# A change to a kernel

A Trainium2 kernel in raw Bass. Each change is traced through the code before it is run; then its result is given, and at the end why.

## The inputs

From the reference program:

~~~python
D_MODEL = 1024
BATCH = 1
SEQ = 256
DEPTH = 2
N_HEADS = 16
HEAD_DIM = D_MODEL // N_HEADS
ATTN_W = N_HEADS * HEAD_DIM
DIL_PAIRS = ((128, 1), (512, 4), (2048, 16))
N_DIL = len(DIL_PAIRS)
BLOCK = 128
KV_RANK = 256
N_IDX_HEADS = 8
IDX_DIM = 64
TOPK_MAX = 256
N_MEM = 256
N_CROSS_HEADS = 4
CROSS_HEAD_DIM = 64
CROSS_WIDTH = N_CROSS_HEADS * CROSS_HEAD_DIM
REL_BUCKETS = 32
REL_MAX_DIST = 2048
D_FF_DENSE = 2816
N_EXPERTS = 8
TOP_K_EXPERTS = 2
D_FF_EXPERT = 3584
RMS_EPS = 1e-6
NEG_INF = -1e30
A_IN = N_DIL * ATTN_W + 2 * ATTN_W + CROSS_WIDTH
B_IN = ATTN_W + KV_RANK + N_IDX_HEADS * IDX_DIM + IDX_DIM + N_IDX_HEADS + CROSS_WIDTH
OUT_IN = ATTN_W + CROSS_WIDTH
N_EVEN = (DEPTH + 1) // 2
N_ODD = DEPTH // 2
kernel_name = "hybrid_dilated_dsa_moe_decoder"
_drawn_inputs = setup_inputs
def setup_inputs(seed: int = 0) -> dict:
    key = jax.random.key(seed)
    ks = iter(jax.random.split(key, 32))
    nrm = lambda shape, fan_in: jax.random.normal(next(ks), shape, jnp.float32) * (fan_in ** -0.5)
    gain = lambda shape: 1.0 + 0.02 * jax.random.normal(next(ks), shape, jnp.float32)
    D = D_MODEL
    return {
        "x": jax.random.normal(next(ks), (BATCH, SEQ, D), jnp.float32),
        "mem": jax.random.normal(next(ks), (BATCH, N_MEM, D), jnp.float32),
        "rel_bias": 0.2 * jax.random.normal(next(ks), (REL_BUCKETS, N_HEADS), jnp.float32),
        "mem_norm": gain((D,)),
        "final_norm": gain((D,)),
        "mixer_norm": gain((DEPTH, D)),
        "ffn_norm": gain((DEPTH, D)),
        "w_mem_kv": nrm((DEPTH, D, 2 * CROSS_WIDTH), D),
        "w_out": nrm((DEPTH, OUT_IN, D), OUT_IN),
        "even_w_in": nrm((N_EVEN, D, A_IN), D),
        "even_w_gate": nrm((N_EVEN, D, D_FF_DENSE), D),
        "even_w_up": nrm((N_EVEN, D, D_FF_DENSE), D),
        "even_w_down": nrm((N_EVEN, D_FF_DENSE, D), D_FF_DENSE),
        "odd_w_in": nrm((N_ODD, D, B_IN), D),
        "odd_kv_norm": gain((N_ODD, KV_RANK)),
        "odd_w_uk": nrm((N_ODD, KV_RANK, N_HEADS, HEAD_DIM), KV_RANK),
        "odd_w_uv": nrm((N_ODD, KV_RANK, N_HEADS, HEAD_DIM), KV_RANK),
        "odd_w_router": nrm((N_ODD, D, N_EXPERTS), D),
        "odd_w_gate": nrm((N_ODD, N_EXPERTS, D, D_FF_EXPERT), D),
        "odd_w_up": nrm((N_ODD, N_EXPERTS, D, D_FF_EXPERT), D),
        "odd_w_down": nrm((N_ODD, N_EXPERTS, D_FF_EXPERT, D), D_FF_EXPERT),
    }
def setup_inputs(seed=0):
    import zlib
    import numpy as np
    out = dict(_drawn_inputs(seed))
    spreads = {}
    factors = {'mem_norm': 4.842, 'final_norm': 2.879, 'odd_kv_norm': 3.261}
    for name, (base, spread) in spreads.items():
        noise = np.random.default_rng([zlib.crc32(name.encode()), seed]).standard_normal(out[name].shape)
        drawn = base * np.exp(spread * noise) if base else spread * noise
        out[name] = __import__('jax').numpy.asarray(drawn.astype(out[name].dtype))
    for name, factor in factors.items():
        out[name] = (out[name] * factor).astype(out[name].dtype)
    return out
~~~

## The kernel

This version passes the check below. Parts that the changes do not touch are left out, as marked.

~~~python
import math
from contextlib import ExitStack
import numpy as np
import concourse.bass as bass
from concourse import mybir
F32 = mybir.dt.float32
F32R = mybir.dt.float32r
I32 = mybir.dt.int32
U32 = mybir.dt.uint32
ALU = mybir.AluOpType
ACT = mybir.ActivationFunctionType
P = 128
D = 1024
DC = D // P
SEQ = 256
TT = SEQ // P
HEADS, HD = 16, 64
PAIRS = HEADS // 2
XPAIRS = 2
NPAIR = PAIRS + XPAIRS
SCALE = HD ** -0.5
# ... lines 22 to 24 left out
NBR = 3
# ... lines 26 to 34 left out
FE = 3584
FT = 512
# ... lines 37 to 42 left out
UNIT = 1024
# ... lines 44 to 47 left out
COPIES = 32
CAUSAL = P + SEQ
C_ID, C_MASK, C_TRI, C_ONES, C_IOTA, C_HOT = 0, 128, 1152, 1280, 1408, 1536
# ... lines 51 to 60 left out
    row, col = np.arange(P)[:, None], np.arange(P)[None, :]
# ... lines 62 to 73 left out
ORDER = [("gate", 0), ("up", 0)]
# ... lines 75 to 80 left out
FFN = [("gate", 0), ("up", 0)]
# ... lines 82 to 86 left out
class Units:
    def __init__(self):
        self.slot, self.previous, self.loads, self.at = [], [], [], {}
        last, loaded = [None] * SLOTS, [0] * SLOTS
        def add(key, slot, loads=1):
# ... lines 92 to 114 left out
U = Units()
# ... lines 116 to 123 left out
class Pair:
    def __init__(self, l, idx, par, span=None):
        self.l, self.idx, self.par = l, idx, par
# ... lines 127 to 129 left out
        self.cross = gs[0] >= PAIRS
        self.nbr = 1 if self.cross or l else NBR
        self.kind = "cross" if self.cross else ("even", "odd")[l]
# ... lines 133 to 141 left out
    def bank(self, m):
        full = (NBR + 2, 3)[self.l]
        g = self.gs[0]
        return 3 + ((full * g if g <= PAIRS else full * PAIRS + g - PAIRS) + m) % 2
def pair_at(l, g):
    return Pair(l, g // 2, g % 2)
def steps(l, engine, one):
    last = PAIRS // 2 - 3
    span = range(0, last + 1)
    with engine.Fori(0, last + 1) as i:
        for par in range(2):
            now = Pair(l, i, par, span)
            nxt = Pair(l, i + (par + 1) // 2, (par + 1) % 2, [k + (par + 1) // 2 for k in span])
            aft = Pair(l, i + 1, par, [k + 1 for k in span])
            one(now, nxt, aft)
    for g in range(2 * (last + 1), NPAIR):
        one(pair_at(l, g), *(pair_at(l, h) if h < NPAIR else None for h in (g + 1, g + 2)))
def build(nc, x, mem, rel_bias, gains, final_norm, consts, w_mem_kv, w_out, even_w_in, even_w_gate,
          even_w_up, even_w_down, odd_w_in, odd_w_uk, odd_w_uv, odd_w_router, odd_w_gate, odd_w_up,
          odd_w_down, out):
    scratch = nc.dram_tensor("bias_rows", [COPIES, HEADS, 384], F32, kind="Internal").ap()
# ... lines 163 to 177 left out
    Q_X = (NBR + 2) * D
    O_C, O_QI = D, D + RANK
    O_KI = O_QI + IDX_HEADS * HD
    O_WI = O_KI + HD
    O_X = O_WI + IDX_HEADS
    with ExitStack() as ctx:
        def sb(name, shape, dt=F32):
            return ctx.enter_context(nc.sbuf_tensor(name, shape, dt))
        def sem(name):
            return ctx.enter_context(nc.semaphore(name))
        ps = ctx.enter_context(nc.psum_tensor("ps", [P, 8, 512], F32))
        big = sb("big", [P, RING * HALF])
        raw = [big[:, s * UNIT:(s + 1) * UNIT] for s in range(SLOTS)]
        bmp = big[:, 6144:9216].rearrange("p (r h b s) -> p r h b s", r=2, h=2, b=NBR)
        bias = big[:, 9216:13312].rearrange("p (h s) -> p h s", h=HEADS)
        ring = [big[:, s * HALF:(s + 1) * HALF] for s in range(RING)]
        w_hi = sb("w_hi", [P, SLOTS, UNIT], F32R)
        w_lo = sb("w_lo", [P, SLOTS, UNIT], F32R)
        X = sb("X", [P, TT, D])
        XH = sb("XH", [P, TT, D])
        h_hi = sb("h_hi", [P, DC, SEQ], F32R)
        h_lo = sb("h_lo", [P, DC, SEQ], F32R)
        m_hi = sb("m_hi", [P, NPAIR, SEQ], F32R)
        m_lo = sb("m_lo", [P, NPAIR, SEQ], F32R)
        con = sb("con", [P, C_N])
        gn = sb("gn", [P, G_N])
        relb = sb("relb", [BUCKETS, HEADS])
        z = sb("z", [P, NBR * CAUSAL])
        pr = sb("pr", [P, NBR * CAUSAL])
        tmp = sb("tmp", [P, CAUSAL])
        pn = sb("pn", [P, 512])
        pts = sb("pts", [P, 512])
        qT = sb("qT", [P, 2, NBR, SEQ])
        kT = sb("kT", [P, 2, SEQ])
        vT = sb("vT", [P, SEQ])
        vN = sb("vN", [P, TT, P])
# ... lines 214 to 221 stand in the diff
        rt = selm
        itab = sb("itab", [P, 4], I32)
        uidx = sb("uidx", [P, TT, 8], U32)
        nar = vT[0:8, :]
        ebuf = qT[0:HEADS, :, :, :].rearrange("h r b n -> h (r b n)")[:, 0:384]
        ident = con[:, C_ID:C_ID + P]
# ... lines 228 to 233 left out
        nmx, den, rden = (small[:, i:i + 4].rearrange("p (r t) -> p r t", r=2) for i in (8, 48, 52))
# ... lines 235 to 242 left out
        esg, eh = qT[:, 0, 0:2, :].rearrange("p b n -> p (b n)"), pts[:, :]
# ... lines 244 to 248 left out
        fin_gain = qiT[:, :, :].rearrange("p c n -> p (c n)")
        Sg = pn[:, 0:256].rearrange("p (t s) -> p t s", t=TT)
        SG = pn[:, 256:512].rearrange("p (t s) -> p t s", t=TT)
        SGT = kiT[:, :]
# ... lines 253 to 263 left out
        tabf = rt[:, 256:260]
        s_x, s_con, s_mem, s_rel = map(sem, ("x_in", "consts_in", "mem_in", "rel_in"))
        s_e, s_eb, s_scrw, s_bias, s_bm = map(sem, ("rel_rows", "rel_rows_sb", "rows_out", "bias_in", "bias_masked"))
        s_ss, s_ms, s_sd, s_rstd, s_xh, s_ntr, s_nhi, s_nlo = map(
            sem, ("sum_squares", "mean_square", "root", "rstd", "normalised", "norm_turned", "norm_hi", "norm_lo"))
        s_xr, s_row0 = map(sem, ("residual_added", "row_tile0_complete"))
# ... lines 270 to 276 stand in the diff
        s_wi, s_qie, s_wie = map(sem, ("idx_weights_turned", "idx_qk_sb", "idx_weights_sb"))
        s_cch, s_ctr, s_chi, s_clo, s_isc, s_rl, s_acc, s_sel, s_tk = map(
            sem, ("latent_chain", "latent_turned", "latent_hi", "latent_lo", "idx_scores", "idx_relu", "idx_added",
                  "keys_chosen", "topk_chain"))
        s_cnt, s_nar, s_lg, s_ex2, s_rch, s_sl, s_rank, s_tab = map(
            sem, ("counts_read", "narrow_sb", "logits", "gate_exp", "route_chain", "chosen", "ranked", "passes_known"))
# ... lines 283 to 286 left out
            sem, ("silu_done", "hidden", "hidden_turned", "hidden_hi", "hidden_lo", "y_out", "combined", "x_added"))
        s_fin, s_out, s_fgin = map(sem, ("final", "stored", "final_gain_in"))
        NORM_MEM, NORM_MIX0, NORM_FFN0, NORM_MIX1, NORM_FFN1, NORM_END = range(6)
        GCOL = (G_MEM, G_MIX0, G_FFN0, G_MIX1, G_FFN1)
        XR = {NORM_MIX0: 0, NORM_FFN0: 2, NORM_MIX1: 4, NORM_FFN1: 6}
        def views(pair, hh):
# ... lines 293 to 307 stand in the diff
            return (ps[:, 2:4, :], ps[:, 4:8:3, :])[t]
        def width(pair, m):
            return RC * P if pair.kind == "odd" and m > 0 else UNIT
        def ring_slot(i):
            return (i + 3) % RING
        def outs(split_unit, now, place):
            if isinstance(now.g, int):
                nexts = [("out", now.l, ch) for ch in range(NPAIR)] + [("ffn", n) for n in range(4 if now.l == 0 else 0)]
                first, count = {(7, 3): (0, 3), (8, 1): (3, 1), (8, 3): (4, 1), (9, 0): (5, 1), (9, 1): (6, 1),
                                (9, 2): (7, 1), (9, 3): (8, 2 + 4 * (now.l == 0))}.get((now.g, place), (0, 0))
                for key in nexts[first:first + count]:
                    split_unit(0, 0, [U.at[key]])
        block = ctx.enter_context(nc.Block())
        @block.sync
        def _(sp):
            def load(i, first, units, src, n=UNIT):
                prev = [U.previous[u] for u in units]
                if prev[0] is not None:
                    sp.wait_ge(s_lo, along(i, first, [p + 1 for p in prev]))
                slot = U.slot[units[0]]
                dst = raw[slot][:, 0:n].rearrange("p (c n) -> p c n", c=src.shape[1])
                sp.dma_start(dst, src).then_inc(s_raw[slot], 16)
            def mat(pair, m):
                l, g = pair.l, pair.g
                if pair.cross:
                    col = (Q_X, O_X)[l] + (g - PAIRS) * P
                    return w_in[l][:, :, col:col + P]
                if l == 0:
                    return w_in[0][:, :, bass.ds(m * D + g * P, P)]
                return (w_in[1], w_uk, w_uv)[m][:, :, bass.ds(g * P, P)]
# ... lines 338 to 340 left out
            def stream_loads(l):
                span = range(1, PAIRS // 2)
                load_pair(pair_at(l, 0))
                load_pair(pair_at(l, 1))
                with sp.Fori(1, PAIRS // 2) as i:
                    for par in range(2):
                        load_pair(Pair(l, i, par, span))
                for g in range(PAIRS, NPAIR):
                    load_pair(pair_at(l, g))
# ... lines 350 to 361 left out
            def ffn_load(i, first, ns):
                kind, c0 = FFN[ns[0]]
                c = along(i, first, [FFN[n][1] for n in ns])
                src = ffn_w[kind][:, bass.ds(c, 1), :] if kind == "down" else ffn_w[kind][:, :, bass.ds(c * P, P)]
                load(i, first, [U.at[("ffn", n)] for n in ns], src)
# ... lines 367 to 376 left out
            for half in range(2):
                dst = raw[U.slot[u]].rearrange("p (c n) -> p c n", c=DC)[:, :, half * HD:(half + 1) * HD]
                sp.dma_start(dst, w_in[1][:, :, O_KI:O_KI + HD]).then_inc(s_raw[U.slot[u]], 16)
# ... lines 380 to 385 left out
            def half_load(i, e):
                (kind, j), h = ORDER[i // 2], i % 2
                if kind == "down":
                    src = expert_w[kind][:, bass.ds(e * (FE // P) + 4 * j + 2 * h, 2), :]
                else:
                    src = expert_w[kind][:, bass.ds(e * DC + 4 * h, 4), j * FT:(j + 1) * FT]
                s = ring_slot(i)
                dst = ring[s].rearrange("p (c n) -> p c n", c=src.shape[1])
                sp.dma_start(dst, src).then_inc(s_ring[s], 16)
# ... lines 395 to 397 left out
            sp.wait_ge(s_at[1]["scores_read"], 2 * PAIRS + 1)
# ... lines 399 to 407 left out
            sp.dma_start(fin_gain, bass.AP(final_norm.tensor, 0, [[0, P], [1, D]])).then_inc(s_fgin, 16)
# ... lines 409 to 424 left out
        def _(pool):
            pool.wait_ge(s_eb, 1)
            src = ebuf.rearrange("h (o j) -> h o j", o=1).broadcast_to([HEADS, COPIES, 384])
            pool.dma_start(scratch.rearrange("p h j -> h p j"), src).then_inc(s_scrw, 16)
            pool.wait_ge(s_scrw, 16)
            for p0 in range(0, P, COPIES):
                skew = bass.AP(scratch.tensor, P - 1 - p0, [[HEADS * 384 - 1, COPIES], [384, HEADS], [1, 256]])
                pool.dma_start(bias[p0:p0 + COPIES, :, :], skew).then_inc(s_bias, 16)
            pool.wait_ge(s_bias, 16 * (P // COPIES))
            pool.wait_ge(s_con, 32)
            def mask_pair(g, par, first):
                if not first:
                    pool.wait_ge(s_at[0]["scores_read"], 2 * g - 1)
                for b in range(NBR):
                    m = con[:, C_MASK + b * 256:C_MASK + (b + 1) * 256].rearrange("p (o s) -> p o s", o=1)
                    nc.gpsimd.tensor_tensor(bmp[:, par, :, b, :], bias[:, bass.ds(2 * g, 2), :],
                                            m.broadcast_to([P, 2, 256]), ALU.add).then_inc(s_bm, 1)
            mask_pair(0, 0, True)
            mask_pair(1, 1, True)
            with pool.Fori(1, PAIRS // 2) as i:
                for par in range(2):
                    mask_pair(2 * i + par, par, False)
        @block.tensor
        def _(pe):
            mm, tr = nc.tensor.matmul, nc.tensor.transpose
            def mm3(dst, a, b, start, stop, **kw):
                mm(dst, a[0], b[0], start=start, stop=False, **kw)
                mm(dst, a[0], b[1], start=False, stop=False, **kw)
                return mm(dst, a[1], b[0], start=False, stop=stop, **kw)
            def split(i, first, units, c, n=UNIT):
                pe.wait_ge(s_lo, along(i, first, [u + 1 for u in units]))
# ... lines 456 to 459 left out
            A_ = slice(None)
            HS, MS, CS = (h_hi, h_lo), (m_hi, m_lo), (c_hi, c_lo)
            def tok(t):
                return slice(t * P, (t + 1) * P)
            def norm_turn(k):
                for c in range(DC):
                    if DC * k + c >= 4:
                        pe.wait_ge(s_nlo, DC * k + c - 3)
                    for t in range(TT):
                        if c == 0:
                            pe.wait_ge(s_xh, TT * k + t + 1)
                        last = tr(norm_bank(c)[:, tok(t)], XH[:, t, c * P:(c + 1) * P], ident)
                    last.then_inc(s_ntr, 1)
            def product(dst, w, src, kc, norm=None):
                for c in range(kc):
                    if norm is not None:
                        pe.wait_ge(s_nlo, DC * norm + c + 1)
                    last = mm3(dst, part(w, A_, c, A_), part(src, A_, c, A_), c == 0, c == kc - 1)
                last.then_inc(s_used, 1)
            def project(pair, m, norm=None):
                S = s_at[pair.l]
# ... lines 481 to 486 stand in the diff
                w = split(pair.idx, pair.span[0], pair.unit(m), kc, width(pair, m))
                product(ps[:, pair.bank(m), 0:SEQ], w, src, kc, norm)
            def turn_values(pair):
# ... lines 490 to 517 stand in the diff
            def mix(pair, hh):
                S = s_at[pair.l]
# ... lines 520 to 527 stand in the diff
                mm(o[:, 0:SEQ], v[:, 0, :], pts[:, 0:SEQ], start=True, stop=False)
                if pair.cross:
                    last = mm(o[:, 0:SEQ], v[:, 1, :], pts[:, SEQ:2 * SEQ], start=False, stop=True)
                else:
                    last = mm(o[:, P:SEQ], v[:, 1, :], pts[:, SEQ:SEQ + P], start=False, stop=True)
                last.then_inc(S["mixed"], 1)
            def out_unit(l, ch):
                if ch == 0:
                    pe.wait_ge(s_at[l]["evacuated"], pair_at(l, NPAIR - 1).before() + 1)
                pe.wait_ge(s_at[l]["mix_lo"], ch + 2)
                w = split(0, 0, [U.at[("out", l, ch)]], 1)
                for t in range(TT):
                    for hf in range(2):
                        last = mm3(out_banks(t)[:, hf, :], part(MS, A_, ch, tok(t)),
                                   part(w, A_, 0, slice(hf * 512, (hf + 1) * 512)), ch == 0, ch == NPAIR - 1,
# ... lines 543 to 545 left out
                last.then_inc(s_used, 1)
            def step(now, nxt, aft):
                l = now.l
                def p(*ms):
                    for m in ms:
                        if nxt is None:
# ... lines 552 to 580 stand in the diff
                pe.sem_inc(s_at[l]["mixed"], 1)
                pe.sem_inc(s_at[l]["probs_turned"], 1)
                first = pair_at(l, 0)
                for m in range(first.mats):
# ... lines 585 to 591 stand in the diff
            pe.wait_ge(s_con, 32)
            pe.wait_ge(s_rel, 16)
            mm(ps[0:HEADS, 2, 0:384], relb[:, :], con[0:BUCKETS, C_HOT:C_HOT + 384], start=True, stop=True).then_inc(s_e, 1)
            norm_turn(NORM_MEM)
            for n in range(8):
                w = split(0, 0, [U.at[("mem", n)]], DC)
# ... lines 598 to 600 left out
                if n % 4 >= 2:
# ... lines 602 to 605 left out
                    for t in range(TT):
                        last = tr(ps[:, 7, tok(t)], vT[:, tok(t)], ident)
# ... lines 608 to 615 left out
            def ffn_unit(i, first, ns, start=False, stop=False, norm=None):
                kind, c0 = FFN[ns[0]]
                c = along(i, first, [FFN[n][1] for n in ns])
                w = split(i, first, [U.at[("ffn", n)] for n in ns], 1 if kind == "down" else DC)
                par = c0 % 2
                if kind == "down":
                    pe.wait_ge(s_fa, c + 1)
                    for t in range(TT):
                        for hf in range(2):
                            last = mm3(ps[:, 2 * t + hf, :], part((f_hi, f_lo), A_, par, tok(t)),
                                       part(w, A_, 0, slice(hf * 512, (hf + 1) * 512)), start, stop, skip_group_check=True)
# ... lines 627 to 632 left out
                product(ps[:, (4 if kind == "gate" else 6) + par, 0:SEQ], w, HS, DC, norm)
            ffn_unit(0, 0, [0], norm=NORM_FFN0)
# ... lines 635 to 646 left out
            def narrow(u, sb_count):
# ... lines 648 to 650 left out
                for t in range(TT):
                    last = tr(ps[:, 7, 256 + t * 8:256 + (t + 1) * 8], nar[:, tok(t)], ident[0:8, 0:8])
# ... lines 653 to 665 left out
            for h in range(IDX_HEADS):
# ... lines 667 to 673 left out
                mm(ps[:, h % 2, P:CAUSAL], qiT[r, h // 2, P:SEQ], kiT[r, :], start=True, stop=True).then_inc(s_isc, 1)
# ... lines 675 to 694 left out
            mm(ps[:, 6, 16:24], ones, sel[:, 1, :], start=False, stop=True).then_inc(s_rank, 1)
# ... lines 696 to 711 left out
            def expert_unit(u, p):
# ... lines 713 to 723 left out
                else:
                    if q == 0:
                        pe.wait_ge(s_silu if kind == "gate" else s_h, NT * p + j + 1)
# ... lines 727 to 740 left out
            with pe.Fori(0, n_pass) as p:
                pe.wait_ge(s_glo, p + 1)
                for u in range(PASS_UNITS):
                    kind, j = ORDER[u // 4]
                    if u % 4 == 0:
# ... lines 746 to 751 left out
                        if kind == "down" and j == NT - 2:
                            gather(p + 1)
                            pe.wait_ge(s_SG, p + 1)
                            for t in range(TT):
                                last = tr(ps[:, 7, tok(t)], SG[:, t, :], ident)
                            last.then_inc(s_sgt, 1)
                        if kind == "down" and j == NT - 1:
# ... lines 759 to 762 left out
        def _(act):
            A = nc.scalar.activation
            def hi(i, first, units, n=UNIT):
                slot = U.slot[units[0]]
                act.wait_ge(s_raw[slot], along(i, first, [16 * U.loads[u] for u in units]))
                prev = [U.previous[u] for u in units]
                if prev[0] is not None:
                    act.wait_ge(s_used, along(i, first, [p + 1 for p in prev]))
                nc.scalar.copy(w_hi[:, slot, 0:n], raw[slot][:, 0:n]).then_inc(s_hi, 1)
            def hi_mat(pair, m):
                if pair is not None and m < pair.mats:
                    hi(pair.idx, pair.span[0], pair.unit(m), width(pair, m))
            def norm_stats(k):
                src = XH if k == NORM_MEM else X
                if k == NORM_MEM:
                    act.wait_ge(s_mem, 16)
                elif k == NORM_MIX0:
# ... lines 780 to 785 left out
                for t in range(TT):
                    if k in XR and XR[k]:
                        act.wait_ge(s_xr, XR[k] - TT + t + 1)
                    last = A((z, pr)[t][:, 0:D], src[:, t, :], ACT.Square, accum_out=ss[:, t:t + 1])
# ... lines 790 to 792 left out
            def norm_hi(k):
                act.wait_ge(s_con, 32)
                dst = m_hi if k == NORM_MEM else h_hi
                for c in range(DC):
                    act.wait_ge(s_ntr, DC * k + c + 1)
                    A(dst[:, c, :], norm_bank(c), ACT.Copy,
                      scale=gn[:, GCOL[k] + c:GCOL[k] + c + 1]).then_inc(s_nhi, 1)
            def evac(pair, m):
                S = s_at[pair.l]
                if pair is None or m >= pair.mats:
                    return
                act.wait_ge(s_used, along(pair.idx, pair.span[0], [u + 1 for u in pair.unit(m)]))
                if not (isinstance(pair.g, int) and pair.g < 2):
                    act.wait_ge(S["mixed"], 2 * pair.g - 1)
                if not pair.cross and m == pair.nbr + 1 and not (isinstance(pair.g, int) and pair.g < 1):
                    act.wait_ge(S["turned_v"], pair.g)
                dst = qT[:, pair.par, m, :] if m < pair.nbr else kT[:, pair.par, :] if m == pair.nbr else vT[:, :]
                nc.scalar.copy(dst, ps[:, pair.bank(m), 0:SEQ]).then_inc(S["evacuated"], 1)
# ... lines 811 to 816 stand in the diff
                last.then_inc(S["exp"], 1)
            def probsT(pair, hh):
                S = s_at[pair.l]
                act.wait_ge(S["probs_turned"], 2 * pair.g + hh + 2)
                act.wait_ge(S["mixed"], 2 * pair.g + hh + 1)
                n = 512 if pair.cross else CAUSAL
                nc.scalar.copy(pts[:, 0:n], ps[:, 5, 0:n]).then_inc(S["probsT"], 1)
            def step(now, nxt, aft):
                S = s_at[now.l]
# ... lines 826 to 861 stand in the diff
                outs(hi, now, 3)
            def stream(l, done):
                act.sem_inc(s_at[l]["probsT"], 1)
                a, b = pair_at(l, 0), pair_at(l, 1)
                for m in range(done, a.mats):
# ... lines 867 to 873 left out
            nc.scalar.copy(ebuf, ps[0:HEADS, 2, 0:384]).then_inc(s_eb, 1)
            hi(0, 0, [U.at[("mem", 0)]])
            norm_hi(NORM_MEM)
            for n in range(1, SLOTS):
                hi(0, 0, [U.at[("mem", n)]])
            norm_stats(NORM_MIX0)
            for n in range(8):
                act.wait_ge(s_used, U.at[("mem", n)] + 1)
                q = 2 * (n // 4) + n % 2
                if n % 4 < 2:
                    nc.scalar.copy(kx[:, q, :], ps[:, 3 + n % 2, 0:SEQ]).then_inc(s_me, 1)
                else:
                    if q:
                        act.wait_ge(s_mvt, q)
                    nc.scalar.copy(vT[:, :], ps[:, 3 + n % 2, 0:SEQ]).then_inc(s_me, 1)
                    if n == 7:
                        hi_mat(pair_at(0, 0), 1)
                        hi_mat(pair_at(0, 0), 2)
                    act.wait_ge(s_mvt, q + 1)
                    nc.scalar.copy(vx[:, q, :, :].rearrange("p t n -> p (t n)"), ps[:, 7, 0:SEQ]).then_inc(s_mv, 1)
                if n + SLOTS < 8:
                    hi(0, 0, [U.at[("mem", n + SLOTS)]])
                if n == 3:
                    norm_hi(NORM_MIX0)
                if n == 6:
                    hi_mat(pair_at(0, 0), 0)
# ... lines 900 to 902 left out
            for n in range(4, SLOTS):
                hi(0, 0, [U.at[("ffn", n)]])
            norm_hi(NORM_FFN0)
            def silu(i, first, ns):
# ... lines 907 to 909 left out
                c = along(i, first, [FFN[n][1] for n in ns])
                act.wait_ge(s_used, along(i, first, [U.at[("ffn", n)] + 1 for n in ns]))
# ... lines 912 to 916 left out
            for n in range(8):
                silu(0, 0, [n])
                hi(0, 0, [after_unit(n)])
# ... lines 920 to 934 left out
            def narrow_out(u, count):
                act.wait_ge(s_used, u + 1)
                nc.scalar.copy(nar, ps[0:8, 7, 0:SEQ]).then_inc(s_nar, 1)
            act.wait_ge(s_used, U.at[("idx", IDX_KEY)] + 1)
            nc.scalar.copy(kiT[:, :], ps[:, 2, 0:SEQ])
            for j in range(2):
                act.wait_ge(s_used, U.at[("idx", IDX_Q + 2 * j + 1)] + 1)
                nc.scalar.copy(qiT[:, 2 * j:2 * j + 2, :].rearrange("p a n -> p (a n)"), ps[:, 3 + j, :]).then_inc(s_qie, 1)
            narrow_out(U.at[("idx", IDX_W)], 1)
            for h in range(IDX_HEADS):
# ... lines 945 to 947 left out
                A(rl[:, h % 2, :], ps[:, h % 2, 0:CAUSAL], ACT.Relu, scale=HD ** -0.5).then_inc(s_rl, 1)
# ... lines 949 to 965 left out
            def expert_hi(u, p, before=None):
# ... lines 967 to 970 left out
                nc.scalar.copy(w_hi[:, slot, :], ring[s][:, (u % 2) * UNIT:(u % 2 + 1) * UNIT]).then_inc(s_hi, 1)
# ... lines 972 to 982 left out
            def hidden_hi(j, p):
                act.wait_ge(s_ht, NT * p + j + 1)
                nc.scalar.copy(e_hi.rearrange("p k n -> p (k n)"), ps[:, 4, :]).then_inc(s_ehi, 1)
            def y_out(need):
                act.wait_ge(s_used, need)
                nc.scalar.copy(ysb, ps[:, 2:4, :].rearrange("p k n -> p (k n)")).then_inc(s_y, 1)
# ... lines 989 to 992 left out
            with act.Fori(0, n_pass) as p:
                for u in range(PASS_UNITS):
# ... lines 995 to 997 left out
                    if v >= 0 and v % 4 == 3:
                        kind, j = ORDER[v // 4]
                        if kind == "gate":
# ... lines 1001 to 1005 left out
                    if v == LAST_TOKENS:
                        gathered(p + 1)
                        act.wait_ge(s_sgt, p + 1)
                        nc.scalar.copy(SGT, ps[:, 7, 0:256]).then_inc(s_sgte, 1)
# ... lines 1010 to 1014 left out
        def _(dve):
            V = nc.vector
            def rest(dst, src, lead):
                return V.tensor_tensor(dst, src, lead.bitcast(F32), ALU.subtract)
            def lo(i, first, units, n=UNIT):
                slot = U.slot[units[0]]
                dve.wait_ge(s_hi, along(i, first, [u + 1 for u in units]))
                rest(w_lo[:, slot, 0:n], raw[slot][:, 0:n], w_hi[:, slot, 0:n]).then_inc(s_lo, 1)
            def lo_mat(pair, m):
                if pair is not None and m < pair.mats:
                    lo(pair.idx, pair.span[0], pair.unit(m), width(pair, m))
            def rest_scaled(dst, src, gain, lead):
                return V.scalar_tensor_tensor(out=dst, in0=src, scalar=gain, in1=lead.bitcast(F32),
                                              op0=ALU.mult, op1=ALU.subtract)
            def norm_rows(k):
                src = XH if k == NORM_MEM else X
                dve.wait_ge(s_ss, k + 1)
                V.tensor_scalar(ms, ss, 1.0 / D, EPS, ALU.mult, ALU.add).then_inc(s_ms, 1)
# ... lines 1033 to 1036 left out
                    dve.wait_ge(s_ntr, DC)
                for t in range(TT):
                    V.tensor_scalar(XH[:, t, :], src[:, t, :], rstd[:, t:t + 1], None, ALU.mult).then_inc(s_xh, 1)
            def norm_lo(k):
                hi_, lo_ = (m_hi, m_lo) if k == NORM_MEM else (h_hi, h_lo)
                for c in range(DC):
# ... lines 1043 to 1073 stand in the diff
                zv, pv, n0 = views(pair, hh)
                dve.wait_ge(S["exp"], n + 1)
                V.reciprocal(rden[:, hh, :], den[:, hh, :]).then_inc(S["dve_rden"], 1)
                src = pv[:, 0, :]
                if pair.nbr == NBR:
                    V.tensor_tensor(tmp[:, :], pv[:, 0, :], pv[:, 1, :], ALU.add).then_inc(S["added"], 1)
                    dve.wait_ge(S["added"], n + 1)
                    V.tensor_tensor(tmp[:, :], tmp[:, :], pv[:, 2, :], ALU.add).then_inc(S["summed"], 1)
                    dve.wait_ge(S["summed"], n + 1)
                    src = tmp[:, :]
                dve.wait_ge(S["dve_rden"], n + 1)
                dve.wait_ge(S["probs_turned"], n + 1)
                for t, (a, b) in enumerate(((0, n0), (n0, n0 + SEQ))):
                    last = V.tensor_scalar(pn[:, a:b], src[:, a:b], rden[:, hh, t:t + 1], None, ALU.mult)
# ... lines 1088 to 1105 stand in the diff
                    lo_mat(aft, 1)
# ... lines 1107 to 1113 stand in the diff
                outs(lo, now, 3)
            def stream(l):
                dve.sem_inc(s_at[l]["scores_read"], 1)
                dve.sem_inc(s_at[l]["mix_lo"], 1)
                if l == 1:
                    choose_keys()
                else:
                    for m in range(pair_at(l, 0).mats):
# ... lines 1122 to 1128 stand in the diff
                    if t == 0:
                        dve.wait_ge(s_row0, n)
                    else:
                        dve.wait_ge(s_used, need)
                    Xt = X[:, t, :].rearrange("p (k n) -> p k n", k=2)
                    V.tensor_tensor(Xt, Xt, banks(t), ALU.add).then_inc(s_xr, 1)
# ... lines 1135 to 1149 left out
            def hidden(i, first, ns):
# ... lines 1151 to 1153 left out
                par = c0 % 2
                c = along(i, first, [FFN[n][1] for n in ns])
                dve.wait_ge(s_fs, c + 1)
                dve.wait_ge(s_used, along(i, first, [U.at[("ffn", n)] + 1 for n in ns]))
                V.tensor_tensor(fh[:, par, :], fsg[:, par, :], ps[:, 6 + par, 0:SEQ], ALU.mult).then_inc(s_fh, 1)
                dve.wait_ge(s_fh, c + 1)
                V.tensor_copy(f_hi[:, par, :], fh[:, par, :]).then_inc(s_fhi, 1)
                dve.wait_ge(s_fhi, c + 1)
                rest(f_lo[:, par, :], fh[:, par, :], f_hi[:, par, :]).then_inc(s_fa, 1)
# ... lines 1163 to 1184 left out
            V.tensor_scalar(wis, ps[:, 7, 256:272].rearrange("p (t k) -> p t k", t=TT), IDX_HEADS ** -0.5, None,
                            ALU.mult).then_inc(s_wie, 1)
            dve.wait_ge(s_wie, 1)
            tiles = ((0, P), (P, CAUSAL))
# ... lines 1189 to 1200 left out
            def meanwhile(k):
                if k == 2:
                    lo_mat(pair_at(1, 0), 0)
                if k == 4:
                    dve.wait_ge(s_cch, 1)
                    V.tensor_scalar(ms, ss, 1.0 / RANK, EPS, ALU.mult, ALU.add).then_inc(s_cch, 1)
# ... lines 1207 to 1221 left out
            def choose_keys():
                tiles = ((0, P), (P, CAUSAL))
                dve.wait_ge(s_acc, IDX_HEADS)
                V.tensor_tensor(scr[:, 1, 0:P], scr[:, 0, 0:P], causal[:, P:SEQ], ALU.add)
                V.tensor_tensor(scr[:, 1, P:CAUSAL], scr[:, 0, P:CAUSAL], causal, ALU.add).then_inc(s_tk, 1)
# ... lines 1227 to 1239 left out
                V.tensor_scalar(scr[:, 1 - cur, :], scr[:, cur, :], -1e35, NEG, ALU.is_gt, ALU.mult).then_inc(s_tk, 1)
                dve.wait_ge(s_tk, n + 1)
                V.tensor_tensor(selm[:, 0:P], scr[:, 1 - cur, 0:P], causal[:, P:SEQ], ALU.add)
                V.tensor_tensor(selm[:, P:CAUSAL], scr[:, 1 - cur, P:CAUSAL], causal, ALU.add).then_inc(s_sel, 1)
# ... lines 1244 to 1273 left out
            V.tensor_tensor(sel, oh0, oh1, ALU.add).then_inc(s_sl, 1)
# ... lines 1275 to 1306 left out
            def summed(a, add, b, into):
# ... lines 1308 to 1339 left out
            def add_rows(p):
                for t in range(TT):
                    dve.wait_ge(s_cmb, TT * p + t + 1)
                    b0 = (5, 2)[t]
                    V.tensor_tensor(X[:, t, :], X[:, t, :], ps[:, b0:b0 + 2, :].rearrange("p k n -> p (k n)"),
                                    ALU.add).then_inc(s_xadd, 1)
# ... lines 1346 to 1348 left out
            with dve.Fori(0, n_pass) as p:
                for u in range(PASS_UNITS):
                    v = u - SLOTS
                    if v >= 0 and v % 4 == 3:
                        kind, j = ORDER[v // 4]
                        if kind == "gate" and j:
                            hidden_lo(j - 1, p)
                        if kind == "up":
                            dve.wait_ge(s_silu, NT * p + j + 2)
                            dve.wait_ge(s_used, PASS_UNITS * p + BASE + v + 1)
                            V.tensor_tensor(eh, esg, ps[:, 1, :], ALU.mult).then_inc(s_h, 1)
# ... lines 1360 to 1377 left out
            for t in range(TT):
                V.tensor_tensor(XH[:, t, :], XH[:, t, :], fin_gain, ALU.mult).then_inc(s_fin, 1)
# ... lines 1380 to 1382 left out
def kernel(**inputs):
# ... lines 1384 to 1392 left out
    for name in _INS:
        arrays[f"in_{name}"] = given[name]
        args.append(nc.dram_tensor(f"in_{name}", given[name].shape, mybir.dt.from_np(given[name].dtype),
                                   kind="ExternalInput").ap())
# ... lines 1397 to 1400 left out
~~~

## The check

Each version is built for the chip and then run in the instruction-level simulator with its race detector on. The run must end, and the outputs must be finite and agree with the reference within bounds. A version can fail by a data race, a semaphore race, a deadlock, NaN or inf, wrong values, a read of memory that it has not written, or a refusal by the build. The simulator fills memory that was never written with NaN and refuses most reads of bytes that still belong to an earlier tile. The race detector takes semaphore waits and drains, with what follows from them, as order. Queue order serves between TensorE's matmuls and transposes, except in the row-tile case below; on another engine it does not order a compute instruction's write after an earlier compute instruction's read, whatever the distance. It also counts as data races, when nothing orders them, two engines on one PSUM bank and 32-partition quadrant, reads included; two matmuls from different row tiles of one tiling mode into one bank and quadrant; and two Pool instructions in which different Q7 cores both read or both write the same 16 partitions, the cores being counted from each operand's start partition. A wait on an engine's compute instruction covers its earlier compute instructions. Most reads of SBUF or PSUM bytes last written under another tensor's name are refused, padding included.

## Change 1, to the kernel above

~~~diff
--- before.py
+++ after.py
@@ -214,8 +214,9 @@
         kx = sb("kx", [P, 2 * XPAIRS, SEQ])
         vx = sb("vx", [P, 2 * XPAIRS, TT, P])
         small = sb("small", [P, 64])
-        qiT = sb("qiT", [P, 4, SEQ])
-        kiT = sb("kiT", [P, SEQ])
+        zq = sb("zq", [P, 5 * SEQ])
+        qiT = zq[:, 0:4 * SEQ].rearrange("p (c n) -> p c n", c=4)
+        kiT = zq[:, 4 * SEQ:5 * SEQ]
         c_hi = sb("c_hi", [P, RC, SEQ], F32R)
         c_lo = sb("c_lo", [P, RC, SEQ], F32R)
         selm = sb("selm", [P, CAUSAL])
@@ -270,7 +271,7 @@
         s_raw = [sem(f"raw_in{s}") for s in range(SLOTS)]
         s_hi, s_lo, s_used = map(sem, ("unit_hi", "unit_lo", "unit_used"))
         names = ("evacuated", "turned_v", "values", "scores", "scores_read", "masked", "max", "exp",
-                 "added", "summed", "probs", "probs_turned", "probsT", "mixed", "mix_hi", "mix_lo", "dve_rden")
+                 "added", "summed", "third_read", "probs", "probs_turned", "probsT", "mixed", "mix_hi", "mix_lo", "dve_rden")
         s_at = [{n: sem(f"{n}{l}") for n in names} for l in range(2)]
         s_me, s_mvt, s_mv = map(sem, ("mem_evacuated", "mem_turned", "mem_values"))
         s_fs, s_fh, s_fhi, s_fa = map(sem, ("ffn_silu", "ffn_hidden", "ffn_hidden_hi", "ffn_hidden_lo"))
@@ -293,15 +294,20 @@
             n0 = SEQ if pair.cross else P
             w = n0 + SEQ
             o = 512 * hh if pair.nbr == 1 else 0
-            return (z[:, o:o + pair.nbr * w].rearrange("p (b s) -> p b s", b=pair.nbr),
+            zs = zq if pair.nbr == NBR and hh else z
+            return (zs[:, o:o + pair.nbr * w].rearrange("p (b s) -> p b s", b=pair.nbr),
                     pr[:, o:o + pair.nbr * w].rearrange("p (b s) -> p b s", b=pair.nbr), n0)
-        def score_banks(pair, hh, t):
+        def score_columns(pair, hh, t, b0, b1):
             if pair.nbr == 1:
                 n0 = SEQ if pair.cross else P
-                return ps[:, hh, (0, n0)[t]:(n0, n0 + SEQ)[t]].rearrange("p (b s) -> p b s", b=1)
-            if t == 0:
-                return ps[:, 0, 0:NBR * P].rearrange("p (b s) -> p b s", b=NBR)
-            return ps[:, 1:3, :].rearrange("p k n -> p (k n)")[:, 0:NBR * SEQ].rearrange("p (b s) -> p b s", b=NBR)
+                src = ps[:, hh, (0, n0)[t]:(n0, n0 + SEQ)[t]]
+            elif t == 0:
+                src = ps[:, hh, b0 * P:b1 * P]
+            elif b1 <= 2:
+                src = ps[:, (2, 7)[hh], b0 * SEQ:b1 * SEQ]
+            else:
+                src = ps[:, pair.bank(pair.nbr), hh * SEQ:(hh + 1) * SEQ]
+            return src.rearrange("p (b s) -> p b s", b=b1 - b0)
         def norm_bank(c):
             return ps[:, (0, 1, 5, 6)[c % 4], 0:SEQ]
         def out_banks(t):
@@ -481,6 +487,8 @@
                 n = pair.before() + m
                 if not (isinstance(n, int) and n < 2):
                     pe.wait_ge(S["evacuated"], n - 1)
+                if pair.l == 0 and m == 0 and norm is None:
+                    pe.wait_ge(S["third_read"], PAIRS if pair.cross else pair.g)
                 src, kc = (CS, RC) if pair.kind == "odd" and m > 0 else (HS, DC)
                 if src is CS:
                     pe.wait_ge(s_clo, RC)
@@ -490,28 +498,33 @@
                 S = s_at[pair.l]
                 pe.wait_ge(S["evacuated"], pair.before() + pair.mats)
                 for t in range(TT):
-                    last = tr(ps[:, 7, tok(t)], vT[:, tok(t)], ident)
+                    last = tr(ps[:, 5, tok(t)], vT[:, tok(t)], ident)
                 last.then_inc(S["turned_v"], 1)
             def keys(pair):
                 return kx[:, pair.l * XPAIRS + pair.gs[0] - PAIRS, :] if pair.cross else kT[:, pair.par, :]
-            def scores(pair, hh):
+            def scores(pair):
                 S = s_at[pair.l]
                 pe.wait_ge(S["evacuated"], pair.before() + (1 if pair.cross else pair.nbr + 1))
-                if pair.l == 0:
-                    pe.wait_ge(S["scores_read"], 2 * pair.g + hh + 1)
-                elif not (isinstance(pair.g, int) and pair.g == 0):
-                    pe.wait_ge(S["scores_read"], 2 * pair.g + hh)
-                r = slice(HD * hh, HD * hh + HD)
+                pe.wait_ge(S["scores_read"], 2 * pair.g + 1)
                 k = keys(pair)
-                for b in range(pair.nbr):
-                    mm(score_banks(pair, hh, 0)[:, b, :], qT[r, pair.par, b, 0:P], k[r, 0:SEQ if pair.cross else P],
-                       start=True, stop=True)
-                    last = mm(score_banks(pair, hh, 1)[:, b, :], qT[r, pair.par, b, P:SEQ], k[r, :], start=True, stop=True)
-                last.then_inc(S["scores"], 1)
+                if pair.nbr == 1:
+                    turns = [[(0, 0), (1, 0)]] * 2
+                else:
+                    turns = [[(1, 2), (0, 0), (0, 1), (0, 2), (1, 0), (1, 1)], [(1, 0), (0, 0), (0, 1), (0, 2), (1, 1), (1, 2)]]
+                for i in range(len(turns[0])):
+                    for hh in range(2):
+                        t, b = turns[hh][i]
+                        r = slice(HD * hh, HD * hh + HD)
+                        last = mm(score_columns(pair, hh, t, b, b + 1)[:, 0, :], qT[r, pair.par, b, tok(t)],
+                                  k[r, 0:SEQ if pair.cross or t else P], start=True, stop=True)
+                        if i == len(turns[0]) - 1:
+                            last.then_inc(S["scores"], 1)
             def turn_probs(pair, hh):
                 S = s_at[pair.l]
                 pe.wait_ge(S["probs"], 2 * pair.g + hh + 1)
                 pe.wait_ge(S["probsT"], 2 * pair.g + hh + 1)
+                if not (pair.cross or hh):
+                    pe.wait_ge(S["values"], pair.g + 1)
                 for a, b in ([(0, 0), (1, 2), (2, 1), (3, 3)] if pair.cross else [(0, 0), (1, 1), (2, 2)]):
                     last = tr(ps[:, 5, tok(b)], pn[:, tok(a)], ident)
                 last.then_inc(S["probs_turned"], 1)
@@ -520,8 +533,6 @@
                 pe.wait_ge(S["probsT"], 2 * pair.g + hh + 2)
                 if hh == 0:
                     pe.wait_ge(S["mix_lo"], pair.g + 1)
-                    if not pair.cross:
-                        pe.wait_ge(S["values"], pair.g + 1)
                 o = ps[HD * hh:HD * hh + HD, 6, :]
                 v = (vx[:, pair.l * XPAIRS + pair.gs[0] - PAIRS, :, :] if pair.cross else vN[:, :, :])
                 v = v[:, :, HD * hh:HD * hh + HD]
@@ -552,29 +563,17 @@
                             out_unit(l, m)
                         elif m < nxt.mats:
                             project(nxt, m)
+                p(0)
                 if not now.cross:
                     turn_values(now)
-                if now.kind == "even":
-                    p(0)
-                    scores(now, 1)
-                    p(1)
-                    turn_probs(now, 0)
-                    p(2, 3)
-                    mix(now, 0)
-                    turn_probs(now, 1)
-                    p(4)
-                    scores(nxt, 0)
-                    mix(now, 1)
-                    return
-                scores(now, 1)
-                p(0)
+                p(1)
                 turn_probs(now, 0)
-                p(1, 2)
+                p(2)
                 mix(now, 0)
-                if nxt is not None:
-                    scores(nxt, 0)
                 p(3)
                 turn_probs(now, 1)
+                if nxt is not None:
+                    scores(nxt)
                 p(4)
                 mix(now, 1)
             def stream(l, norm=None, behind_queries=None):
@@ -585,7 +584,7 @@
                     project(first, m, norm if m == 0 else None)
                     if m == 0 and behind_queries is not None:
                         behind_queries()
-                scores(first, 0)
+                scores(first)
                 steps(l, pe, step)
                 for ch in range(OUT_IN_STEP, NPAIR):
                     out_unit(l, ch)
@@ -811,6 +810,8 @@
             def exps(pair, hh):
                 S = s_at[pair.l]
                 act.wait_ge(S["max"], 2 * pair.g + hh + 1)
+                if pair.kind == "even" and hh:
+                    act.wait_ge(S["summed"], 2 * pair.g + 1)
                 zv, pv, n0 = views(pair, hh)
                 for t, (a, b) in enumerate(((0, n0), (n0, n0 + SEQ))):
                     last = A(pv[:, :, a:b], zv[:, :, a:b], ACT.Exp, bias=nmx[:, hh, t:t + 1], accum_out=den[:, hh, t:t + 1])
@@ -826,36 +827,37 @@
                 def e(m):
                     if nxt is not None and m < nxt.mats:
                         evac(nxt, m)
-                if not now.cross:
-                    act.wait_ge(S["turned_v"], now.g + 1)
-                    nc.scalar.copy(vN[:, :, :].rearrange("p t n -> p (t n)"), ps[:, 7, 0:SEQ]).then_inc(S["values"], 1)
+                def values():
+                    if not now.cross:
+                        act.wait_ge(S["turned_v"], now.g + 1)
+                        nc.scalar.copy(vN[:, :, :].rearrange("p t n -> p (t n)"), ps[:, 5, 0:SEQ]).then_inc(S["values"], 1)
                 exps(now, 0)
+                e(0)
+                values()
                 if now.kind == "even":
-                    e(0)
                     hi_mat(aft, 0)
                     e(1)
+                    exps(now, 1)
                     hi_mat(aft, 1)
-                    exps(now, 1)
                     probsT(now, 0)
                     e(2)
                     hi_mat(aft, 2)
                     e(3)
+                    probsT(now, 1)
                     hi_mat(aft, 3)
-                    probsT(now, 1)
                     e(4)
                     hi_mat(aft, 4)
                 else:
+                    exps(now, 1)
+                    outs(hi, now, 0)
+                    e(1)
+                    probsT(now, 0)
                     hi_mat(aft, 0)
-                    outs(hi, now, 0)
-                    exps(now, 1)
-                    e(0)
-                    probsT(now, 0)
                     outs(hi, now, 1)
-                    e(1)
                     e(2)
+                    probsT(now, 1)
                     hi_mat(aft, 1)
                     hi_mat(aft, 2)
-                    probsT(now, 1)
                     outs(hi, now, 2)
                 act.wait_ge(S["mixed"], 2 * now.g + 3)
                 nc.scalar.copy(m_hi[:, bass.ds(now.g, 1), :].rearrange("p o n -> p (o n)"), ps[:, 6, 0:SEQ]).then_inc(S["mix_hi"], 1)
@@ -1043,31 +1045,35 @@
                     dve.wait_ge(s_nhi, DC * k + c + 1)
                     rest_scaled(lo_[:, c, :], norm_bank(c), gn[:, GCOL[k] + c:GCOL[k] + c + 1],
                                 hi_[:, c, :]).then_inc(s_nlo, 1)
-            def head_scores(pair, hh):
+            def read_scores(pair, hh, t, b0, b1):
+                zv, pv, n0 = views(pair, hh)
+                dst = zv[:, b0:b1, (0, n0)[t]:(n0, n0 + SEQ)[t]]
+                src = score_columns(pair, hh, t, b0, b1)
+                if pair.cross:
+                    return V.tensor_scalar(dst, src, SCALE, None, ALU.mult)
+                cols = slice(P, SEQ) if t == 0 else slice(0, SEQ)
+                add = bmp[:, pair.par, hh, b0:b1, cols] if pair.l == 0 else bias[:, bass.ds(2 * pair.g + hh, 1), cols]
+                return V.scalar_tensor_tensor(out=dst, in0=src, scalar=SCALE, in1=add, op0=ALU.mult, op1=ALU.add)
+            def head_scores(pair):
                 S = s_at[pair.l]
-                n = 2 * pair.g + hh
-                zv, pv, n0 = views(pair, hh)
-                dve.wait_ge(S["scores"], n + 1)
-                if pair.kind == "even" and hh == 0:
+                if pair.kind == "even":
                     dve.wait_ge(s_bm, NBR * pair.g + NBR)
-                tiles = ((0, n0), (n0, n0 + SEQ))
-                for t, (a, b) in enumerate(tiles):
-                    src = score_banks(pair, hh, t)
-                    if pair.cross:
-                        last = V.tensor_scalar(zv[:, :, a:b], src, SCALE, None, ALU.mult)
-                        continue
-                    cols = slice(P, SEQ) if t == 0 else slice(0, SEQ)
-                    add = bmp[:, pair.par, hh, :, cols] if pair.l == 0 else bias[:, bass.ds(n, 1), cols]
-                    last = V.scalar_tensor_tensor(out=zv[:, :, a:b], in0=src, scalar=SCALE, in1=add,
-                                                  op0=ALU.mult, op1=ALU.add)
-                last.then_inc(S["scores_read"], 1)
-                dve.wait_ge(S["scores_read"], n + 2)
-                if pair.kind == "odd":
-                    V.tensor_tensor(zv[:, 0, :], zv[:, 0, :], selm[:, :], ALU.add).then_inc(S["masked"], 1)
-                    dve.wait_ge(S["masked"], n + 1)
-                for t, (a, b) in enumerate(tiles):
-                    last = V.tensor_reduce(nmx[:, hh, t:t + 1], zv[:, :, a:b], mybir.AxisListType.XY, ALU.max, negate=True)
-                last.then_inc(S["max"], 1)
+                    dve.wait_ge(S["scores"], 2 * pair.g + 2)
+                    read_scores(pair, 0, 1, 2, 3)
+                    read_scores(pair, 1, 1, 2, 3).then_inc(S["third_read"], 1)
+                for hh in range(2):
+                    n = 2 * pair.g + hh
+                    zv, pv, n0 = views(pair, hh)
+                    dve.wait_ge(S["scores"], n + 1)
+                    read_scores(pair, hh, 0, 0, pair.nbr)
+                    read_scores(pair, hh, 1, 0, min(pair.nbr, 2)).then_inc(S["scores_read"], 1)
+                    dve.wait_ge(S["scores_read"], n + 2)
+                    if pair.kind == "odd":
+                        V.tensor_tensor(zv[:, 0, :], zv[:, 0, :], selm[:, :], ALU.add).then_inc(S["masked"], 1)
+                        dve.wait_ge(S["masked"], n + 1)
+                    for t, (a, b) in enumerate(((0, n0), (n0, n0 + SEQ))):
+                        last = V.tensor_reduce(nmx[:, hh, t:t + 1], zv[:, :, a:b], mybir.AxisListType.XY, ALU.max, negate=True)
+                    last.then_inc(S["max"], 1)
             def head_probs(pair, hh):
                 S = s_at[pair.l]
                 n = 2 * pair.g + hh
@@ -1088,18 +1094,14 @@
                 last.then_inc(S["probs"], 1)
             def step(now, nxt, aft):
                 S = s_at[now.l]
+                head_probs(now, 0)
+                lo_mat(aft, 0)
                 if now.kind == "even":
-                    head_probs(now, 0)
-                    head_scores(now, 1)
-                    lo_mat(aft, 0)
                     lo_mat(aft, 1)
                     head_probs(now, 1)
-                    for m in range(2, 5):
-                        lo_mat(aft, m)
+                    lo_mat(aft, 2)
+                    lo_mat(aft, 3)
                 else:
-                    head_scores(now, 1)
-                    head_probs(now, 0)
-                    lo_mat(aft, 0)
                     outs(lo, now, 0)
                     outs(lo, now, 1)
                     head_probs(now, 1)
@@ -1107,7 +1109,9 @@
                     lo_mat(aft, 2)
                     outs(lo, now, 2)
                 if nxt is not None:
-                    head_scores(nxt, 0)
+                    head_scores(nxt)
+                if now.kind == "even":
+                    lo_mat(aft, 4)
                 dve.wait_ge(S["mix_hi"], now.g + 1)
                 rest(m_lo[:, bass.ds(now.g, 1), :].rearrange("p o n -> p (o n)"), ps[:, 6, 0:SEQ],
                      m_hi[:, bass.ds(now.g, 1), :].rearrange("p o n -> p (o n)")).then_inc(S["mix_lo"], 1)
@@ -1122,7 +1126,7 @@
                         lo_mat(pair_at(l, 0), m)
                 for m in range(pair_at(l, 1).mats):
                     lo_mat(pair_at(l, 1), m)
-                head_scores(pair_at(l, 0), 0)
+                head_scores(pair_at(l, 0))
                 steps(l, dve, step)
             def residual(n, need, banks):
                 for t in range(TT):
~~~

### Trace

1. Hunks, in order.
- `qiT` and `kiT` become views of `zq` (5*256 = 1280 columns).
- A semaphore `third_read` is added.
- `views` puts even head 1 scores in `zq`. `score_columns` uses banks 0/1 (t=0), 2/7 (t=1, branches 0 and 1) and `pair.bank(3)` (t=1, branch 2, 256 columns per head).
- `project` m=0 waits on `third_read`.
- The value turn moves from bank 7 to bank 5.
- `scores` issues both heads interleaved. The `values` wait moves to `turn_probs`.
- The PE step and `stream` are reordered.
- ACT `exps` gains a `summed` wait for even head 1. The ACT step is reordered.
- DVE `head_scores` handles both heads, and `head_scores(now, 1)` leaves the step between `head_probs(now, 0)` and `head_probs(now, 1)`.

2. `zq`. Does an even head fit? `NBR * CAUSAL` = 3*384 = 1152 ≤ 1280. It is one tensor name for every view, so layer 1's writes of `qiT` and `kiT` stay under the name that later reads use. Space is the same as before, 4*256+256 columns. This closes.

3. Third-branch bank, g=0: `bank(3)` = 3+3%2 = 4. m=4 of pair 0 is in bank 3, and m=0 of pair 1 is in 3+5%2 = 4. Could that projection overwrite unread scores? It waits `third_read` ≥ `pair.g` = 1, raised by `read_scores(pair, 1, 1, 2, 3).then_inc(S["third_read"], 1)` for pair 0. Middle, g=3: bank(3)=3+18%2=3, and pair 4 m=0 is 3+20%2=3, wait 4. Last, g=7: bank 3, cross pair 8 m=0 bank 3+40%2=3, wait 8. Before the write, `evacuated` ≥ before+4 covers the old m=3 contents. DVE reads bank(3) while PE writes m=4 and ACT evacuates it in the other bank. No collision.

4. Bank 5. `turn_values(now)` writes columns 0:256 of bank 5, where ACT `probsT` reads. The previous pair's last `probsT` read must be finished: `mix(prev,1)` waited `probsT` ≥ 2(g-1)+3 before this turn on the same queue, which covers it. `turn_probs(now,0)` then waits `values` ≥ g+1 before overwriting. For a cross pair there is no value turn. Closed.

5. Progress. ACT: exps(0), e(0), values, e(1), exps(1), probsT(0). PE: p(0), turn_values, p(1), turn_probs(0), p(2), mix(0), p(3), turn_probs(1), scores(nxt). `exps(now,1)` needs `summed` 2g+1, which DVE raises in `head_probs(now,0)` after `exp` 2g+1. For e(0) and e(1), `mixed` ≥ 2(g+1)-1 = 2g+1, which is the initial 1 plus 2g mixes, already reached. `scores(nxt)` needs `scores_read` ≥ 2g+3, and after pair g that is 1+2g+2. `evacuated` before+4 is met by e(3), which follows probsT(0) on ACT and p(3) on PE. No cycle appears here.

6. `pr`. Both even heads use `pr[:, 0:1152]`. Head 1's exp overwrites it after `act.wait_ge(S["summed"], 2 * pair.g + 1)`, and the `summed` add is the last even reader. This write is ordered.

7. `tmp`. The even head's DVE chain is: add into `tmp` (`added`), wait, add into `tmp` (`summed`), wait, then two `tensor_scalar(pn[:, a:b], src[:, a:b], ...)` reads of `tmp`, the last one raising `probs`. Head 1 begins by writing `tmp` again. What orders that write after head 0's two reads? In the old code `head_scores(now, 1)` stood between, with the self-wait `dve.wait_ge(S["scores_read"], n + 2)` on an instruction issued after those reads. Also, `exp` for head 1 depended on a `max` issued after them. Both links are moved out of that gap.

8. Search for a replacement, pair g=0. Between the heads DVE does `lo_mat(aft, 0)` and `lo_mat(aft, 1)`, waiting `s_hi`, and then `exp` ≥ 2.
- Exp 2 comes from ACT after `max` ≥ 2, raised in `head_scores(pair 0)` before the reads, and `summed` ≥ 1, which is also before them.
- ACT's e(0) and e(1) wait on PE's p(0) and p(1), which precede `turn_probs(now, 0)`, the PE wait on `probs`. `values` waits `turned_v`, also earlier.
- The `s_hi` waits come through `hi_mat(aft, 0)` and `hi_mat(aft, 1)`. With 6 slots (`bmp` begins at 6144 = 6*1024) and 5 units a pair, unit m in slot m, their previous occupants are nxt's m=0 and nxt's m=1, both used before `turn_probs(now, 0)`. The loads wait only for old `s_lo` counts.
- `dve.wait_ge(S["probs_turned"], n + 1)`, which would reach `probs`, comes after the `tmp` adds of head 1, as does the `dve_rden` wait.

So no wait leads from the `tmp` reads to head 1's write. VectorE queue order does not order a write after an earlier read in this check, and the Trainium skill warns that the DVE drain is not a data-visibility fence. At g=3 and g=7 it is the same; g=0 is the first. This is a data race on `tmp`. Between pairs, `head_scores(nxt)` with its self-wait restores the order.

9. Row tiles. Head 0 uses rows 0-63 and head 1 rows 64-127. Head 0's (1,2) is at i=0 and head 1's (1,2) at i=5, both into `pair.bank(3)`, all quadrants, with no wait between them. Does queue order serve? The skill's PSUM page leaves synchronising different row tiles in one bank to software, and the check excludes queue order across row tiles. The ten matmuls of spacing are distance, not a semaphore order. All other columns keep one head per bank: 0/1, 2/7, and 0/1 for single-branch pairs. This is a second candidate for the same class, and `stream` meets it already in `scores(first)`.

10. The rest. In `read_scores`, `zv` third-block writes for the next pair follow `head_probs(now, 1)`, whose `exp` wait covers ACT's reads of `z` and `zq`. The DVE max reduces also precede those exps through `max`. Each vector operation has one PSUM input and fp32 SBUF output, which is legal.

11. Weighing. Nothing found points to a build refusal, deadlock or never-written read. Two accesses lack order on every schedule: the row-tile pair in the third-branch bank, met first, and the write of `tmp` over head 0's reads. The values could well come out right in practice, but the detector should stop the run with a data race.

Verdict before the run: it fails with a data race (chance of passing: 12 in 100).

### Result

The version failed with a data race.

~~~text
PsumBankConflict: PSUM bank conflict (core 0): PE WRITE(ps) and the earlier PE WRITE(ps) both use PSUM bank 4, partitions 0-31, and nothing orders them: the earlier instruction is PE instruction #354 and engine PE is only synchronized with PE instructions through #329. PSUM collision: two Tensor Engine matmuls from different row tiles (stationary operands at SBUF partitions 0 and 64, tiling mode 64x128) write the same PSUM bank quadrant (partitions 0-127 and 0-127) without ordering. The PE array runs different row tiles of one tiling mode concurrently; on trn2 this is NRT error 1004 (PSUM_COLLISION) at 4 or more fp32 columns per matmul and silently wrong sums at 1-2 columns.
Prior Instruction I-2006 :  PE Matmult wait:S[scores_read0]>=1 out=[dt.float32@ps_set+2048:[[4096, 128], [1, 256]]] in=[dt.float32@kT_set:[[512, 64], [1, 256]], dt.float32@qT_set+640:[[1536, 64], [1, 128]]] start_tensor_calc=True stop_tensor_calc=True tile_size=(64, 128) tile_position=(0, 0) 
Current Instruction I-2017 :  PE Matmult out=[dt.float32@ps_set+2304:[[4096, 128], [1, 256]]] in=[dt.float32@kT_set+32768:[[512, 64], [1, 256]], dt.float32@qT_set+98944:[[1536, 64], [1, 128]]] start_tensor_calc=True stop_tensor_calc=True tile_size=(64, 128) tile_position=(64, 0)  update:S[scores0]++1
~~~

## Why change 1 failed

Another version passed the same check. Against the failing version:

~~~diff
--- before.py
+++ after.py
@@ -271,7 +271,7 @@
         s_raw = [sem(f"raw_in{s}") for s in range(SLOTS)]
         s_hi, s_lo, s_used = map(sem, ("unit_hi", "unit_lo", "unit_used"))
         names = ("evacuated", "turned_v", "values", "scores", "scores_read", "masked", "max", "exp",
-                 "added", "summed", "third_read", "probs", "probs_turned", "probsT", "mixed", "mix_hi", "mix_lo", "dve_rden")
+                 "added", "summed", "third_left", "third_read", "probs", "probs_turned", "probsT", "mixed", "mix_hi", "mix_lo", "dve_rden")
         s_at = [{n: sem(f"{n}{l}") for n in names} for l in range(2)]
         s_me, s_mvt, s_mv = map(sem, ("mem_evacuated", "mem_turned", "mem_values"))
         s_fs, s_fh, s_fhi, s_fa = map(sem, ("ffn_silu", "ffn_hidden", "ffn_hidden_hi", "ffn_hidden_lo"))
@@ -515,8 +515,12 @@
                     for hh in range(2):
                         t, b = turns[hh][i]
                         r = slice(HD * hh, HD * hh + HD)
+                        if (hh, b) == (1, 2) and t:
+                            pe.wait_ge(S["third_left"], pair.g + 1)
                         last = mm(score_columns(pair, hh, t, b, b + 1)[:, 0, :], qT[r, pair.par, b, tok(t)],
                                   k[r, 0:SEQ if pair.cross or t else P], start=True, stop=True)
+                        if (hh, b) == (0, 2) and t:
+                            last.then_inc(S["third_left"], 1)
                         if i == len(turns[0]) - 1:
                             last.then_inc(S["scores"], 1)
             def turn_probs(pair, hh):
@@ -1082,6 +1086,8 @@
                 V.reciprocal(rden[:, hh, :], den[:, hh, :]).then_inc(S["dve_rden"], 1)
                 src = pv[:, 0, :]
                 if pair.nbr == NBR:
+                    if hh:
+                        dve.wait_ge(S["probs"], n)
                     V.tensor_tensor(tmp[:, :], pv[:, 0, :], pv[:, 1, :], ALU.add).then_inc(S["added"], 1)
                     dve.wait_ge(S["added"], n + 1)
                     V.tensor_tensor(tmp[:, :], tmp[:, :], pv[:, 2, :], ALU.add).then_inc(S["summed"], 1)
~~~

In `scores`, the two heads take `qT` and `kT` rows 0-63 and 64-127, so their matmuls are different row tiles. For t=1, branch 2, `score_columns` sends both to `ps[:, pair.bank(pair.nbr), hh * SEQ:(hh + 1) * SEQ]`. For pair 0 that is bank 3 + 3 % 2 = 4, at offsets 2048 and 2304, as the message prints.

`turns` issues head 0's `(1, 2)` first (I-2006) and head 1's last (I-2017, which updates `scores0`). Ten matmuls stand between them and no wait does. The message gives the last PE synchronisation as #329, before #354. The deciding rule, in the check, the message and the PSUM skill page, is that queue order does not cover different row tiles of one tiling mode in one bank and quadrant.

The repair increments `third_left` on head 0's matmul and makes head 1's wait for `pair.g + 1`. That is completion of the earlier write, so it cures the ordering.

On a chip, the skill page measured error 1004 for such writes at 4 or more columns, and here there are 256. Whether these two overlap across ten intervening matmuls was not run. The hazard is real, but harm at this distance is unsettled.

The trace in hindsight. The forecast was right. Step 9 decided it: it named both `(1, 2)` matmuls, the shared bank, the ten matmuls between them and the first meeting in `scores(first)`, all as in the message. Step 3's banks recount correctly.

Step 8 took 6 slots from where `bmp` begins, because the `SLOTS` line is left out. Its `tmp` race is not in the message, and the failing run does not settle it. The code supports it: no printed wait leads from head 0's `tmp` reads to head 1's first write. The passing version does not have it, since `dve.wait_ge(S["probs"], n)` with n = 2g+1 waits for head 0's last `pn` write before `tmp` is overwritten.

To carry over. When a change interleaves TensorE matmuls whose operands start at different row-tile partitions, list the PSUM bank of each output and require a wait or an explicit drain wherever two row tiles of one tiling mode share a bank and quadrant, however many matmuls lie between.
